# A change to a kernel

A Trainium2 kernel in raw Bass. Each change is traced through the code before it is run; then its result is given, and at the end why.

## The inputs

From the reference program:

~~~python
D_MODEL = 1024
BATCH = 1
SEQ = 256
DEPTH = 2
GRID_W = 64
CTX_LEN = 256
N_EVEN = (DEPTH + 1) // 2
N_ODD = DEPTH // 2
EPS = 1e-6
ROPE_HEAD_DIM = 64
ROPE_FREQS = ROPE_HEAD_DIM // 4
ROPE_BASE = 10000.0
SC_WIDTH = D_MODEL // 2
DA_HEADS = 4
DA_HEAD_DIM = ROPE_HEAD_DIM
DA_V_DIM = 2 * DA_HEAD_DIM
DA_QK_WIDTH = DA_HEADS * 2 * DA_HEAD_DIM
DA_WIDTH = DA_HEADS * DA_V_DIM
Q_BLOCK = 128
EVEN_SPLITS = (SC_WIDTH, 2 * SC_WIDTH, 3 * SC_WIDTH, 3 * SC_WIDTH + DA_QK_WIDTH, 3 * SC_WIDTH + 2 * DA_QK_WIDTH)
EVEN_IN = 3 * SC_WIDTH + 2 * DA_QK_WIDTH + DA_WIDTH
EVEN_OUT = SC_WIDTH + DA_WIDTH
POOL_WINDOWS = (2, 4, 8, 16)
POOL_RADII = tuple(w // 2 for w in POOL_WINDOWS)
POOL_GROUPS = 4
POOL_WIDTH = D_MODEL // 2
POOL_GROUP_DIM = POOL_WIDTH // POOL_GROUPS
RET_HEADS = 4
RET_QK_DIM = ROPE_HEAD_DIM
RET_V_DIM = 2 * RET_QK_DIM
RET_QK_WIDTH = RET_HEADS * RET_QK_DIM
RET_WIDTH = RET_HEADS * RET_V_DIM
RET_CHUNK = 128
ODD_OUT = POOL_WIDTH + RET_WIDTH
TOP_K = 4
def setup_inputs(seed=0):
    out = dict(first_inputs(seed))
    for name, value in second_inputs(seed + 1).items():
        if name != "x":
            out[name + "_2"] = value
    return out
def setup_inputs(seed=0):
    import zlib
    import numpy as np
    out = dict(_drawn_inputs(seed))
    spreads = {}
    factors = {'da_q_norm': 5.52,
     'da_k_norm': 4.811,
     'da_lq1': 7.666,
     'da_lk1': 8.0,
     'da_lq2': 6.449,
     'da_lk2': 8.0,
     'da_subln_g': 2.728,
     'pool_scale': 3.641,
     'ret_gn_g': 6.269,
     'ffn_conv_b': 8.0,
     'g_post_mix_2': 2.937,
     'attn_norm_w_2': 2.945,
     'hgrn_lb_2': 3.703,
     'hgrn_norm_w_2': 6.402,
     'g_post_ffn_2': 4.393,
     'b_router_2': 4.231,
     'b_gu_2': 8.0,
     'b_down_2': 8.0}
    for name, (base, spread) in spreads.items():
        noise = np.random.default_rng([zlib.crc32(name.encode()), seed]).standard_normal(out[name].shape)
        drawn = base * np.exp(spread * noise) if base else spread * noise
        out[name] = __import__('jax').numpy.asarray(drawn.astype(out[name].dtype))
    for name, factor in factors.items():
        out[name] = (out[name] * factor).astype(out[name].dtype)
    return out
~~~

## The kernel

This version passes the check below. Parts that the changes do not touch are left out, as marked.

~~~python
from contextlib import ExitStack
import numpy as np
import concourse.bass as bass
from concourse import mybir
ALU = mybir.AluOpType
ACT = mybir.ActivationFunctionType
AX = mybir.AxisListType
F32 = mybir.dt.float32
I32 = mybir.dt.int32
P = 128
D = 1024
DC = D // P
S = 256
T2 = 512
FFN = 2816
FC = FFN // P
EPS = 1e-6
LAM0 = 0.2
NE = 32
# ... lines 20 to 25 stand in the diff
HC = 32
VEC = [("cin", 16), ("c2", 8), ("mod_b0", 48), ("n1_0", 8), ("n2_0", 8), ("scw", 12), ("qg", 1), ("kg", 1),
       ("lq1", 1), ("lk1", 1), ("lq2", 1), ("lk2", 1), ("subln", 1), ("hlb", 8),
       ("mod_b1", 48), ("mod_b2", 48), ("n1_1", 8), ("n2_1", 8),
       ("pscale", 4), ("decf", 4), ("decb", 4), ("gng", 1),
       ("fcw_0", 66), ("fcw_1", 66), ("fcb_0", 22), ("fcb_1", 22),
       ("gpm", 8), ("gqm", 8), ("anw", 4), ("hnw", 4), ("gpf", 8), ("gqf", 8),
       ("bgu", 512), ("bdn", 256)]
TAB = [("ones", 256), ("eps", 1), ("ident", 128), ("bd64", 128), ("rot", 128), ("cos", 256), ("sin", 256),
       ("tri", 128), ("hmask", 128), ("rbase", 256), ("iota", 2 * CAP), ("bidx", MAXB + 1),
       ("hreset", 256), ("fold4", NE), ("fold", 64)]
LATE = [("lncnt", 512), ("invc", 1024)]
def offsets(spec):
    at, out = 0, {}
    for name, n in spec:
        out[name] = (at, n)
        at += n
    return out, at
VOFF, NV = offsets(VEC)
TOFF, NT = offsets(TAB)
VLATE, TLATE = VOFF["mod_b1"][0], TOFF["tri"][0]
def tables():
# ... lines 48 to 66 left out
    q = np.arange(S)
    d = q[:, None] - q[None]
    cnt = ((d >= 0) & (d <= 128)).astype(np.float32) + ((d >= 0) & (d % 4 == 0)) + ((d >= 0) & (d % 16 == 0))
    cnt = cnt.reshape(2, P, S).transpose(1, 0, 2)
    t["lncnt"] = np.where(cnt > 0, np.log(np.maximum(cnt, 1.0)), -1e30).reshape(P, -1)
    t["rbase"] = q[None] - p[:, None]
    invc = np.stack([1.0 / (np.minimum(q + r + 1, S) - np.maximum(q - r, 0)) for r in (1, 2, 4, 8)])
    t["invc"] = np.broadcast_to(invc.reshape(1, -1), (P, 4 * S))
    t["iota"] = np.broadcast_to(np.arange(2 * CAP) % CAP, (P, 2 * CAP))
    t["bidx"] = np.broadcast_to(np.arange(MAXB + 1), (P, MAXB + 1))
    t["hreset"] = np.broadcast_to((q % HC != 0), (P, S))
    t["eps"] = np.full((P, 1), EPS)
    t["fold4"] = p[:, None] % NE == np.arange(NE)[None]
    t["fold"] = p[:, None] % 64 == np.arange(64)[None]
    return [np.ascontiguousarray(np.concatenate([np.asarray(t[n], np.float32).reshape(P, w) for n, w in spec], axis=1))
            for spec in (TAB, LATE)]
def program(nc, xin, vec, tab, late, brouter, mod_w, ev_w_in, ev_w_out, od_w_in, od_w_out, pool_w,
            ffn_w_up, ffn_w_down, w_ada, w_in2, w_out2, w_router, w_gu, w_down, out):
    with ExitStack() as ctx:
        def sb(name, shape, dt=F32):
# ... lines 87 to 97 stand in the diff
        gsc = sb("gsc", [P, 6, DC, 2])
        cs = sb("cs", [P, DC, 32])
        sel = sb("sel", [P, 64])
        sm = sb("sm", [P, 128])
        brow = sb("brow", [1, NE])
        rows = sb("rows", [P, 2, 256])
        topi = sb("topi", [P, 8], mybir.dt.uint32)
        wr = sb("wr", [P, DC, NE])
        itab = rows.rearrange("p a b -> p (a b)")[:, 0:3 * (MAXB + 1)].bitcast(I32).rearrange("p (r b) -> p r b", r=3)
        bank = [ctx.enter_context(nc.psum_tensor(f"bank{i}", [P, 512], F32)) for i in range(8)]
        def V(name, a=0, b=None):
            at, n = VOFF[name]
            return vecs[:, at + a:at + (n if b is None else b)]
        def V1(name, i=0):
            return V(name, i, i + 1)
        def C(name, a=0, b=None):
            at, n = TOFF[name]
            return tabs[:, at + a:at + (n if b is None else b)]
        ident, ones, bd64, rotm = C("ident"), C("ones", 0, P), C("bd64"), C("rot")
        def late_row(i):
            return xT[:, i, S:T2]
        lncnt, invc = [[late_row(i) for i in r] for r in (range(2, 4), range(4, 8))]
        def Qh(h):
            return big[:, h, :]
        def Kh(h):
            return big[:, 4 + h, :]
        def Vt(tt):
            return big[:, 8 + tt, :]
        def Yc(j):
            return big[:, 12 + j, :]
        def Oh(h):
            return big[:, 16 + h, :]
        bank_full = [sem(f"bank_full{i}") for i in range(8)]
        bank_free = [sem(f"bank_free{i}") for i in range(8)]
        w_full = [sem(f"w_full{i}") for i in range(RING)]
        w_used = sem("w_used")
        names = {}
        def G(name):
            if name not in names:
                names[name] = sem(name)
            return names[name]
# ... lines 139 to 142 left out
        places = []
        ring_now = [RING]
        ring_use = [[0, -1] for _ in range(RING)]
        def place():
            i = min(range(ring_now[0]), key=lambda i: ring_use[i][1])
            uses, last = ring_use[i]
            ring_use[i] = [uses + 1, len(places)]
            places.append((i, uses, last))
            return i, uses
        def full(eng, key):
            b, n = turn[key]
            eng.wait_ge(bank_full[b], n + 1)
            return bank[b]
# ... lines 156 to 188 left out
        CAT2 = [half(32 + i) for i in range(8)]
        OA = QA
        OA_ALL = big[:, 0:2, :].rearrange("p a (b s) -> p (a b) s", s=S)
        OR = KA
        Y2 = [half(i) for i in range(8)]
        YF = CAT2
        KDT = [half(40), half(46)]
        AM = [half(41), half(47)]
        ST = [[big[:, 21 + n // 4, P * (n % 4):P * (n % 4) + P] for n in range(8)],
              [hT[:, 4 + n // 2, S + P * (n % 2):S + P * (n % 2) + P] for n in range(8)]]
        def a2_heads(tiles, u):
            qt, hs = A2[u]
            q0 = 64 * (hs[0] % 2)
            return tiles[q0:q0 + 64, hs[0] // 2:hs[0] // 2 + len(hs), P * qt:P * qt + P]
        def a2_turned(c):
            return (0, 1, 2, 3) if c < 2 else (0, 1, 4, 5)
        def a2_stat(u):
            return sm[:, 8 * (u % 4):8 * (u % 4) + 8]
        def DECAY(h):
            return sm[:, 64 + 8 * h:72 + 8 * h]
# ... lines 209 to 215 stand in the diff
        GL = big[:, 6, :]
        LI = big[:, 7, :]
        SI = big[:, 8, :]
        AV = big[:, 9, :]
        AC = big[:, 10, :]
# ... lines 221 to 228 stand in the diff
        posn = big[:, 13, 0:64].rearrange("p (t e) -> p t e", t=2)
        gate = big[:, 13, 64:128].rearrange("p (t e) -> p t e", t=2)
        offt = big[:, 13, 128:128 + MAXB + 1]
        lg = big[:, 13, 192:256].rearrange("p (t e) -> p t e", t=2)
        lr = big[:, 13, 256:320].rearrange("p (t e) -> p t e", t=2)
        msk = big[:, 13, 320:384].rearrange("p (t e) -> p t e", t=2)
        cum = big[:, 13, 384:416]
        rt = big[:, 13, 416:512]
        le = big[:, 14, 0:NE]
        le2 = big[:, 14, NE:2 * NE]
        col = big[:, 14, 2 * NE:2 * NE + 3]
        diag = big[:, 15, 0:2 * (MAXB + 1)]
        LP = GL[:, 0:S]
        pgain = sm[:, 112:120]
        NPAIR = FC
        HSUM = [wring[:, NARROW + i // 2, 1024 * (i % 2):1024 * (i % 2) + 1024].rearrange("p (k s) -> p k s", k=4)
                for i in range(4)]
        WSUM = [wring[:, NARROW + 2 + i, :].rearrange("p (t k n) -> p t k n", t=4, k=4) for i in range(2)]
        PART = [[wring[:, NARROW + 4, 768 * i + S * x:768 * i + S * x + S] for x in range(3)] for i in range(2)]
        COUT = [tmp[:, 4:6, :], big[:, 22:24, :]]
        PRODUCTS = {}
        order = 0
        for i in range(NPAIR + 1):
            for name in (("first", "t4", "t2", "t1", "b21", "t3") if i == 0 else
                         ("first", "b22", "t2", "t1", "b21", "t3", "t4")):
# ... lines 254 to 259 left out
        PAIR_SLOT = {}
        SUMMED = [(0, 5)] + [(1, part) for part in range(5)] + [(2, 1), (2, 2)]
        at_half = [wring[:, NARROW + i // 2, D * (i % 2):D * (i % 2) + D] for i in range(10)]
        MODW = at_half[0:3]
        LATEW, LATE_SUM = [wring[:, 9, 0:D], wring[:, 9, D:], wring[:, 10, 0:D]], [wring[:, 11, 0:D], wring[:, 11, D:]]
        ACC = [at_half[6:8], at_half[3:5], at_half[5:7], at_half[7:8], at_half[8:9], at_half[9:10],
# ... lines 266 to 272 left out
        MOE = {}
# ... lines 274 to 277 left out
        def _(pe):
            pending = [0]
            def mm(o, l, r, start, stop, inc=None):
                ins = pe.matmul(o, l, r, start=start, stop=stop, skip_group_check=True)
                if inc is not None:
                    ins.then_inc(inc, 1)
                elif pending[0]:
# ... lines 285 to 287 left out
            def claim(key, b=None):
                if b is None:
# ... lines 290 to 296 left out
            def slot(src):
                stream.append(src)
                i, uses = place()
                pe.wait_ge(w_full[i], 16 * (uses + 1))
                return wring[:, i, :]
# ... lines 302 to 324 left out
            def modulation(m, part):
                w = (mod_w[0], mod_w[1], w_ada[0])[m].rearrange("(p t) n -> p t n", t=8)
                bk, fl = claim(("mr", m, part), 7)
                for s in range(4):
                    ws = slot((w[:, 2 * s:2 * s + 2, D * part:D * part + D], 2048)).rearrange("p (k n) -> p k n", k=2)
                    for k in range(2):
                        t = 2 * s + k
                        for g in range(4):
                            mm(bk[32 * g:32 * g + 32, 0:256], cs[:, t, :], ws[:, k, 256 * g:256 * g + 256],
                               t == 0, t == 7, fl if t == 7 and g == 3 else None)
                    done()
            def reduce(m, part):
                i = SUMMED.index((m, part))
                ws = ACC[i]
# ... lines 339 to 342 left out
                for x, acc in enumerate(ws):
                    last = x == len(ws) - 1
# ... lines 345 to 348 left out
            def turn_rows(m, part):
                freed(pe, ("mr", m, part))
                bk, fl = claim(("mod", m, part), 6 if m == 0 or (m == 1 and part % 2 == 0) else 7)
                for i in range(2):
                    ins = pe.transpose(bk[:, P * i:P * i + P], rows[:, part % 2, P * i:P * i + P], ident)
                ins.then_inc(fl, 1)
            def project(keys, src, n, T, wait=True, first=0, tok0=0):
                ws = slot(src).rearrange("p (k n) -> p k n", k=8)
                for cc, key in enumerate(keys):
                    bk, fl = claim(key)
                    for k in range(DC):
                        if wait:
                            hwait(n, k)
                        mm(bk[:, 0:T], ws[:, k, P * cc:P * cc + P], hT[:, k, tok0:tok0 + T],
                           k == 0, k == DC - 1, fl if k == DC - 1 else None)
                done()
            def project_rows(tag, w, c0, n, tiles, cols=range(2)):
                for s in cols:
                    ws = slot(colsrc(w, c0 + 256 * s)).rearrange("p (k n) -> p k n", k=8)
                    for tt in tiles:
                        bk, fl = claim((tag, s, tt))
                        for k in range(DC):
                            hwait(n, k)
                            mm(bk[:, 0:256], hT[:, k, P * tt:P * tt + P], ws[:, k, :],
                               k == 0, k == DC - 1, fl if k == DC - 1 else None)
                    done()
            def contract(tag, w, srcs, T, waits, behind=None, between=None):
                ng = (len(srcs) + 7) // 8
                for pair in range(4):
                    b2 = [claim((tag, 2 * pair + cc)) for cc in range(2)]
                    for g in range(ng):
                        k0, k1 = 8 * g, min(8 * g + 8, len(srcs))
                        ws = slot(colsrc(w, 256 * pair, 256, k0, k1)).rearrange("p (k n) -> p k n", n=256)
                        for cc in range(2):
                            for k in range(k0, k1):
# ... lines 384 to 386 left out
                                mm(b2[cc][0][:, 0:T], ws[:, k - k0, P * cc:P * cc + P], srcs[k],
# ... lines 388 to 393 left out
            def ffn_seven(l, T):
# ... lines 395 to 400 left out
                def weights(ws, kh, nh):
                    return [ws[:, 4 * kh + k, P * nh:P * nh + P] for k in range(4)]
# ... lines 403 to 414 left out
                for i in range(NPAIR):
# ... lines 416 to 428 left out
                    product(i, "first", x0, weights(own[i], 0, 0), moving(0, 0), True)
# ... lines 430 to 448 left out
                PAIR_SLOT["down", l] = len(places)
# ... lines 450 to 478 left out
                ring_now[0] = RING
                PAIR_SLOT["back", l] = len(places) - 1
                for i in range(NARROW, RING):
# ... lines 482 to 538 left out
            def fill(u, held):
                ws = held.rearrange("p (k n) -> p k n", k=8)
                if u < 4:
                    bk, fl = claim(("v0", 1, u))
                    for k in range(DC):
                        mm(bk[:, 0:256], hT[:, k, P * u:P * u + P], ws[:, k, :], k == 0, k == DC - 1,
                           fl if k == DC - 1 else None)
                else:
                    part, j = FILL[u]
                    bk, fl = claim(("g", part, j))
                    for k in range(DC):
                        mm(bk[:, :], ws[:, k, P * (j % 2):P * (j % 2) + P], hT[:, k, :], k == 0, k == DC - 1,
                           fl if k == DC - 1 else None)
            for u in range(len(UNITS) + 2):
                if u < len(UNITS):
# ... lines 554 to 556 left out
                    elif u >= 4 and u % 2 == 0:
# ... lines 558 to 569 left out
            PAIR_SLOT["out"] = len(places)
            PAIR_SLOT["free"] = max(ring_use[i][1] for i in range(NARROW, RING)) + 1
# ... lines 572 to 617 left out
            ws = slot((pool_w[0].rearrange("g c d -> c g d"), 512))
            for g in range(4):
                pe.wait_ge(G("pooled"), g + 1)
                bk, fl = claim(("pw", g))
                mm(bk[:, 0:S], ws[:, P * g:P * g + P], RCAT[g], True, True, fl)
# ... lines 623 to 626 left out
            PAIR_SLOT["free_late"] = max(ring_use[i][1] for i in range(NARROW, RING)) + 1
# ... lines 628 to 658 left out
            def a_pv(pair):
# ... lines 660 to 663 left out
                for i in range(len(hs)):
                    for kt in range(qt + 1):
                        for u, (bk, fl) in zip(pair, bks):
                            h = A2[u][1][i]
                            q0 = 64 * (h % 2)
                            at = P * (i * (qt + 1) + kt)
                            last = i == len(hs) - 1 and kt == qt
                            mm(bk[q0:q0 + 64, P * i:P * i + P], VA[kt][:, 64 * h:64 * h + 64],
                               tmp[:, 4 + u % 2, at:at + P], i == 0 and kt == 0, last, fl if last else None)
# ... lines 673 to 733 left out
            contract("wo2", w_out2[0], CAT2, S, lambda k: pe.wait_ge(G("cat2"), k + 1))
            stat("post", ones, [hT[:, c, 0:S] for c in range(DC)], lambda c: freed(pe, ("wo2", c)))
# ... lines 736 to 766 left out
            turn_rows(2, 5)
            pe.wait_ge(G("mask"), 2)
            for tt in range(2):
                bk, fl = claim(("rank", tt))
                mm(bk[:, 0:NE], C("tri"), msk[:, tt, :], True, tt == 0, fl if tt == 0 else None)
                if tt:
                    mm(bk[:, 0:NE], ones, msk[:, 0, :], False, True, fl)
            bk, fl = claim("count")
            for tt in range(2):
                mm(bk[:, 0:NE], ones, msk[:, tt, :], tt == 0, tt == 1, fl if tt else None)
            turn_h2(1)
            pe.wait_ge(G("diag"), 1)
            bk, fl = claim("tab")
            mm(bk[:, 0:2 * (MAXB + 1)], ones, diag, True, True, fl)
            pe.wait_ge(G("gates"), 1)
            bk, fl = claim("gt")
            for tt in range(2):
                for r in range(4):
                    ins = mm(bk[NE * r:NE * r + NE, P * tt:P * tt + P], gate[:, tt, :], ident, tt == 0, tt == 1)
            ins.then_inc(fl, 1)
            base = len(stream)
# ... lines 788 to 796 stand in the diff
                if inc is not None:
                    ins.then_inc(inc, 1)
            def halves(bk, i):
                return bk[CAP * i:CAP * i + CAP, :]
            def kchunk(x, k):
                at = P * (k % 4) + CAP * (k // 4)
                return x[:, at:at + CAP]
            def gather(sels, inc):
                pe.wait_ge(G("m_sel"), sels)
                for tt in range(2):
                    for i in range(2):
                        last = tt == 1 and i == 1
                        xmm(halves(bank[7], i), SEL[:, tt, :], H2[:, tt, T2 * i:T2 * i + T2], tt == 0, tt == 1,
                            G("m_rows") if last else inc if (tt == 0 and i == 0) else None)
            def flip(dst, src, n, inc):
                for c in range(n):
                    ins = pe.transpose(dst[:, P * c:P * c + P], src[:, P * c:P * c + P], ident)
                ins.then_inc(inc, 1)
            def turn_act(hf):
                for c in (2 * hf, 2 * hf + 1):
                    at = 256 * (c // 2) + c % 2
                    ins = pe.transpose(bank[6 + c // 2][:, P * c:P * c + P], AV[:, at:at + 255:2], ident)
                    if c % 2:
                        ins.then_inc(G("m_at"), 1)
            def token_ids(sels, inc):
                pe.wait_ge(G("m_sel"), sels)
                for tt in range(2):
                    xmm(bank[7][0:1, 0:CAP], IDS[:, tt:tt + 1], SEL[:, tt, :], tt == 0, tt == 1,
                        G("m_rows") if tt else inc)
            def bias():
# ... lines 827 to 835 stand in the diff
                            inc = G("m_glu") if q == 1 else G("m_lin")
                        elif t < 7 and q == 3:
                            inc = G("moe_used")
                        elif t == 0 and q == 0:
                            inc = first
                        xmm(halves(bank[4 + q // 2], q % 2), kchunk(XG, t), ws[:, T2 * q:T2 * q + T2], False, t == 7, inc)
            def down(e, n, ss=range(4)):
# ... lines 843 to 849 stand in the diff
                            last = j == 1 and i == 1
                            xmm(halves(bank[6], i), kchunk(AC, k), ws[:, j, T2 * i:T2 * i + T2], k == 0, k == 7,
                                (G("m_y") if s == 3 else G("moe_used")) if last else None)
            def scatter(inc=None, halfway=None):
                for c4 in range(4):
                    if c4 == 2 and halfway:
                        halfway()
                    for i in range(2):
                        c = 4 * i + c4
                        xmm(bank[c // 2][:, S * (c % 2):S * (c % 2) + S],
                            YK[CAP * i:CAP * i + CAP, P * c4:P * c4 + P], SGT[CAP * i:CAP * i + CAP, :],
                            False, False, inc if c == 7 else None)
            for b in range(4, 8):
                pe.wait_ge(bank_free[b], turns[b])
            freed(pe, "bg")
            pe.wait_ge(G("tables"), 2)
            gather(1, None)
            nblk = pe.value_load(itab[0:1, 2, MAXB:MAXB + 1], min_val=NE, max_val=MAXB - 1)
            pe.wait_ge(G("m_rows_out"), 1)
            flip(bank[7], XS, 4, G("m_x"))
# ... lines 870 to 872 left out
            gate_up(range(8), 0)
            gather(2, G("moe_used"))
            freed(pe, "bd")
            freed(pe, "gt")
            accs = [claim(("acc", r), r)[0] for r in range(4)]
            for i in range(2):
                for r in range(4):
                    of = slice(NE * r, NE * r + NE)
                    xmm(accs[r][:, S * i:S * i + S], BD[of, P * i:P * i + P], GT[of, :], i == 0, True)
            pe.wait_ge(G("m_act"), 1)
            turn_act(0)
            pe.wait_ge(G("m_rows_out"), 2)
            flip(bank[7], XS, 4, G("m_x"))
            pe.wait_ge(G("m_xg"), 2)
            turn_act(1)
            pe.wait_ge(G("m_lin_in"), 1)
            pe.wait_ge(G("m_oh"), 2)
            bias()
            down(0, 1, range(2))
            token_ids(3, None)
            down(0, 1, range(2, 4))
# ... lines 894 to 903 stand in the diff
                    pe.wait_ge(G("m_oh"), b + 2)
                    pe.wait_ge(G("m_lin_in"), b + 1)
                pe.wait_ge(G("m_yk"), b)
                scatter(None, banks_read)
                bias()
                pe.wait_ge(G("m_act"), b + 1)
                turn_act(0)
                pe.wait_ge(G("m_tok"), b + 1)
                turn_act(1)
                down(e, b + 1)
            pe.wait_ge(G("m_xg"), nblk + 1)
            pe.wait_ge(G("m_gs"), nblk)
            flip(bank[7], SGS.rearrange("p t s -> p (t s)"), 2, G("m_gt"))
            pe.wait_ge(G("m_sgt"), nblk)
            pe.wait_ge(G("m_yk"), nblk)
            scatter(G("moe_done"))
            pe.wait_ge(G("m_lin_in"), nblk)
            for n, c in enumerate((0, 1, 2, 3, 6, 7, 4, 5)):
                if c < 6:
                    pe.wait_ge(G("fin_sq_act"), c + 1)
# ... lines 924 to 927 left out
        def _(act):
            chain = [0]
            def link(ins):
                chain[0] += 1
                ins.then_inc(G("act_chain"), 1)
                act.wait_ge(G("act_chain"), chain[0])
# ... lines 934 to 967 left out
            def ffn_seven(l, T):
                half = T // 2
                for i in range(NPAIR + 1):
                    if i < NPAIR:
                        act.wait_ge(G(f"st_prod{l}"), PRODUCTS[i, "first"])
# ... lines 973 to 998 left out
            def take_rows(m, part):
# ... lines 1000 to 1003 left out
                release(A(rows[:, part % 2, :], bk[:, 0:256], ACT.Copy), ("mr", m, part))
# ... lines 1005 to 1229 left out
            for c in range(DC):
                bk = full(act, ("wo2", c))
                A(Y2[c], bk[:, 0:S], ACT.Copy, scale=pgain[:, c:c + 1])
                release(A(hT[:, c, 0:S], bk[:, 0:S], ACT.Square), ("wo2", c))
# ... lines 1234 to 1253 left out
            def take_rows_x(n):
                act.wait_ge(G("m_rows"), n)
                A(XS, bank[7][:, :], ACT.Copy).then_inc(G("m_rows_out"), 1)
            def take_columns(n):
                act.wait_ge(G("m_xn"), n - 2)
                act.wait_ge(G("m_lin"), n - 1)
                A(XG, XN, ACT.Copy).then_inc(G("m_xg"), 1)
# ... lines 1261 to 1263 left out
            def take_act(n):
                for hf in range(2):
                    act.wait_ge(G("m_at"), 2 * n + hf - 1)
# ... lines 1267 to 1271 left out
            nblk = act.value_load(itab[0:1, 2, MAXB:MAXB + 1], min_val=NE, max_val=MAXB - 1)
# ... lines 1273 to 1276 left out
            with act.Fori(1, nblk) as b:
# ... lines 1278 to 1290 left out
        def _(dve):
            chain = [0]
            v = dve
            def link(ins):
                chain[0] += 1
                ins.then_inc(G("dve_chain"), 1)
                dve.wait_ge(G("dve_chain"), chain[0])
            def TT(o, a, b, op):
                return v.tensor_tensor(o, a, b, op)
            def TS(o, a, s1, s2, op0, op1=None):
                return v.tensor_scalar(o, a, s1, s2, op0, op1) if op1 is not None else v.tensor_scalar(o, a, s1, None, op0)
# ... lines 1302 to 1333 left out
            def accumulate(m, part, ts=range(8)):
                i = SUMMED.index((m, part))
                for t in ts:
# ... lines 1337 to 1353 left out
            def weight_sums(l, i):
                at, uses, last = places[PAIR_SLOT[l, i]]
                ws = wring[:, at, :].rearrange("p (k n) -> p k n", k=8)
                b11, b12, b21, b22 = ws[:, 0:4, 0:P], ws[:, 0:4, P:], ws[:, 4:8, 0:P], ws[:, 4:8, P:]
                t1, t2, t3, t4 = (WSUM[i % 2][:, t] for t in range(4))
                dve.wait_ge(w_full[at], 16 * (uses + 1))
# ... lines 1360 to 1502 left out
            def conv_gates(part, j):
# ... lines 1504 to 1513 left out
                elif part == 0:
# ... lines 1515 to 1638 left out
            def hgrn_states(h):
# ... lines 1640 to 1643 left out
                for tt in range(2):
                    ins = v.copy_predicated(am[:, P * tt:P * tt + P], C("hmask").bitcast(I32), bk[:, P * tt:P * tt + P])
# ... lines 1646 to 1697 left out
            for tt in range(2):
# ... lines 1699 to 1705 left out
                link(TS(msk[:, tt, :], C("iota", 0, NE), idxf[:, 0:1], None, ALU.is_equal))
                for i in range(1, 4):
                    ins = STT(msk[:, tt, :], C("iota", 0, NE), idxf[:, i:i + 1], msk[:, tt, :], ALU.is_equal, ADD)
# ... lines 1709 to 1720 left out
            bk = full(dve, "count")
            link(TS(nb, bk[:, 0:NE], float(CAP), 1.0, ALU.is_gt, ADD))
            for i in range(2, 4):
                ins = STT(nb, bk[:, 0:NE], float(CAP * i), nb, ALU.is_gt, ADD)
                if i == 2:
                    link(ins)
            release(ins, "count")
            freed(dve, "count")
# ... lines 1729 to 1733 left out
            link(v.tensor_reduce(col[:, 1:2], le2, AX.X, ALU.max))
            TS(col[:, 0:1], col[:, 0:1], float(NE - 1), None, ALU.min)
            link(TS(col[:, 2:3], col[:, 1:2], minus_p, -float(CAP), ADD, MUL))
            TS(diag[:, 0:MAXB + 1], C("ident", 0, MAXB + 1), col[:, 0:1], None, MUL)
            link(TS(diag[:, MAXB + 1:], C("ident", 0, MAXB + 1), col[:, 2:3], None, MUL))
            TS(sm[:, 126:127], sm[:, 32:33], 1.0, None, MUL).then_inc(G("diag"), 1)
            for tt in range(2):
                TS(IDS[:, tt:tt + 1], minus_p, -1.0, float(P * tt), MUL, ADD)
            TS(itab[:, 1, 0:NE], cum, -1.0, None, ADD)
            link(v.tensor_copy(itab[:, 2, MAXB:MAXB + 1], cum[:, NE - 1:NE]))
            TS(sm[:, 123:124], sm[:, 32:33], 1.0, None, MUL).then_inc(G("tables"), 1)
            for tt in range(2):
                dve.wait_ge(G("gate_exp"), tt + 1)
                link(v.tensor_tensor_reduce(out=gate[:, tt, :], in0=rt[:, 32 * tt:32 * tt + 32], in1=msk[:, tt, :],
                                            scale=1.0, scalar=0.0, op0=MUL, op1=ADD,
                                            accum_out=sm[:, 106 + tt:107 + tt]))
                link(v.reciprocal(sm[:, 108 + tt:109 + tt], sm[:, 106 + tt:107 + tt]))
                link(TS(gate[:, tt, :], gate[:, tt, :], sm[:, 108 + tt:109 + tt], None, MUL))
            TS(sm[:, 125:126], sm[:, 32:33], 1.0, None, MUL).then_inc(G("gates"), 1)
            bk = full(dve, "tab")
# ... lines 1754 to 1759 stand in the diff
                    ins = TS(SEL[:, tt, :], C("iota", 0, CAP), offt[:, bass.ds(b, 1)], posn[:, tt, bass.ds(e, 1)], ADD,
                             ALU.is_equal)
                ins.then_inc(G("m_sel"), 1)
            def one_hot(e):
                one = C("fold").rearrange("p (l e) -> p l e", l=2)[:, :, bass.ds(e, 1)]
                v.tensor_copy(OH, one.to_broadcast([P, 2, CAP])).then_inc(G("m_oh"), 1)
            def gselect(e, b, n):
                for tt in range(2):
                    ins = TS(SGS[:, tt, :], C("iota"), offt[:, bass.ds(b, 1)], posn[:, tt, bass.ds(e, 1)], ADD,
                             ALU.is_equal)
                ins.then_inc(G("m_gs_raw"), 1)
                dve.wait_ge(G("m_gs_raw"), n)
                for tt in range(2):
                    ins = TS(SGS[:, tt, :], SGS[:, tt, :], gate[:, tt, bass.ds(e, 1)], None, MUL)
                ins.then_inc(G("m_gs"), 1)
            def take_x(n):
                dve.wait_ge(G("m_x"), n)
                v.tensor_copy(XG, bank[7][:, :]).then_inc(G("m_xg"), 1)
            def activate(n, e):
                dve.wait_ge(G("m_glu"), n)
                TS(GL, bank[4][:, :], 7.0, None, ALU.min).then_inc(G("m_glu_in"), 1)
                one_hot(e)
                dve.wait_ge(G("m_lin"), n)
                TS(LI, bank[5][:, :], 7.0, -7.0, ALU.min, ALU.max).then_inc(G("m_lin_in"), 1)
                dve.wait_ge(G("m_glu_in"), n)
                dve.wait_ge(G("m_lin_in"), n)
                STT(LI, LI, 1.0, GL, ADD, MUL).then_inc(G("m_prod"), 1)
                dve.wait_ge(G("m_prod"), n)
                dve.wait_ge(G("m_sig"), n)
                TT(AV, LI, SI, MUL).then_inc(G("m_act"), 1)
            def take_ids(n, held):
                dve.wait_ge(G("m_rows"), n + 1)
                if held is not None:
                    dve.wait_ge(G("m_xn"), held)
                v.tensor_copy(ITOK[0:1, :], bank[7][0:1, 0:CAP]).then_inc(G("m_tok"), 1)
# ... lines 1795 to 1800 stand in the diff
            select(0, 0)
            e1 = dve.value_load(itab[0:1, 0, 1:2], min_val=0, max_val=NE - 1)
            dve.wait_ge(G("m_rows"), 1)
            select(e1, 1)
            take_x(1)
            activate(1, e1)
            e2 = dve.value_load(itab[0:1, 0, 2:3], min_val=0, max_val=NE - 1)
            dve.wait_ge(G("m_rows"), 2)
            select(e2, 2)
# ... lines 1810 to 1815 stand in the diff
                take_y(b)
                gselect(ep, b - 1, b)
                dve.wait_ge(G("m_rows"), b + 2)
                select(es, b + 2)
                activate(b + 1, en)
                take_ids(b + 2, b)
            fgain = sm[:, 112:120]
            TT(fgain, V("gqf"), modv[:, 2, 40:48, 0], MUL)
            el = dve.value_load(itab[0:1, 0, bass.ds(nblk - 1, 1)], min_val=0, max_val=NE - 1)
            gselect(el, nblk - 1, nblk)
            take_y(nblk)
            dve.wait_ge(G("moe_done"), 1)
            link(v.tensor_copy(big[:, 19, :], bank[3][:, :]))
            y = big[:, 19, :].rearrange("p (c s) -> p c s", s=S)
            TT(hT[:, 6:8, 0:S], y, y, MUL).then_inc(G("fin_sq_dve"), 1)
            dve.wait_ge(G("fin_rstd"), 1)
            for c in range(DC):
                ins = STT(YF[c], bank[c // 2][:, S * (c % 2):S * (c % 2) + S], fgain[:, c:c + 1], tmp[:, 0, 0:S], MUL, MUL)
                if c < DC - 1:
                    ins.then_inc(G("y_final"), 1)
# ... lines 1836 to 1839 left out
        def _(pool):
            source = hT.rearrange("p (i c) t -> p i c t", i=2)
            target = XN.rearrange("p (c i s) -> p i c s", c=4, i=2)
            pool.wait_ge(G("tables"), 2)
            nblk = pool.value_load(itab[0:1, 2, MAXB:MAXB + 1], min_val=NE, max_val=MAXB - 1)
            with pool.Fori(1, nblk) as b:
                pool.wait_ge(G("m_tok"), b)
                pool.wait_ge(G("m_xg"), b + 1)
                pool.tensor_tensor(PACE, IDS[0:1, 0:1], IDS[0:1, 1:2], ALU.add)
                for g in range(CAP // 16):
                    _, toks = nc.values_load_multi_w_load_instructions(
                        ITOK[0:1, 16 * g:16 * g + 16], engines=[pool.engine], min_val=0, max_val=S - 1,
                        skip_runtime_bounds_check_because="each is 0 or the number of one token, below S")
                    for i, t in enumerate(toks):
                        s = 16 * g + i
                        ins = pool.tensor_copy(target[:, :, :, s:s + 1], source[:, :, :, bass.ds(t, 1)])
                ins.then_inc(G("m_xn"), 1)
            for c in range(DC - 1):
                pool.wait_ge(G("y_final"), c + 1)
                pool.tensor_tensor(xT[:, c, 0:S], xT[:, c, 0:S], YF[c], ALU.add).then_inc(G("x_final"), 1)
        @block.sync
# ... lines 1861 to 1871 stand in the diff
                    sp.wait_ge(w_used, min(last + 1, n))
                if last == PAIR_SLOT["back", 0]:
                    for part in range(5):
                        full(sp, ("mr", 1, part))
                if last == PAIR_SLOT["back", 1]:
                    full(sp, ("mr", 2, 1))
                    full(sp, ("mr", 2, 2))
            def load_mod(n):
                m, part = SUMMED[n // 8]
                t = n % 8
                if n == 0:
                    sp.wait_ge(w_used, PAIR_SLOT["free"])
                if n == 8:
                    sp.wait_ge(G("st_prod0"), PRODUCTS[NPAIR - 1, "b22"])
                    sp.wait_ge(G("st_out0"), NPAIR)
                if n == 48:
                    sp.wait_ge(G("st_prod1"), PRODUCTS[NPAIR - 1, "b22"])
                    sp.wait_ge(G("st_out1"), NPAIR)
                if n >= 3:
                    sp.wait_ge(G("mod_acc"), summed[n - 2])
                w = (mod_w[0], mod_w[1], w_ada[0])[m].rearrange("(p t) n -> p t n", t=8)
                sp.dma_start(mod_tile(n), w[:, t, D * part:D * part + D]).then_inc(G(f"modw_in{n % 3}"), 16)
            at = PAIR_SLOT["down", 0] + NARROW - 1
            beside = {PAIR_SLOT["out"] + NARROW - 1: range(0, 8), at: range(8, 16), at + 1: range(16, 28),
                      at + 2: range(28, 38), at + 3: range(38, 48), PAIR_SLOT["down", 1] + NARROW - 1: range(48, 56),
                      PAIR_SLOT["down", 1] + NARROW: range(56, 64)}
            for n, (src, w) in enumerate(stream):
                wait_free(n)
                load(n, src, w)
                for k in beside.get(n, ()):
                    load_mod(k)
            def expert(s, e):
                if s < GUC:
                    return w_gu[0, e, P * s:P * s + P, :]
# ... lines 1906 to 1921 stand in the diff
            sp.wait_ge(G("stored"), 16 * DC)
def columns(a):
    return np.asarray(a).reshape(-1, P).T
def kernel(**inputs):
    import concourse.bacc as _bacc
    from concourse.bass_utils import run_bass_kernel_spmd as _run
    i = {k: np.asarray(a) for k, a in inputs.items()}
    packed = {
        "cin": np.stack([i["c"][0].reshape(P, 8), i["c_ctx"].reshape(P, 8)], axis=2).reshape(P, 16),
        "c2": i["c_2"][0].reshape(P, 8),
        "mod_b0": columns(i["mod_b"][0]), "mod_b1": columns(i["mod_b"][1]), "mod_b2": columns(i["b_ada_2"][0]),
        "n1_0": columns(i["norm1_g"][0]), "n2_0": columns(i["norm2_g"][0]),
        "n1_1": columns(i["norm1_g"][1]), "n2_1": columns(i["norm2_g"][1]),
        "scw": columns(i["sc_conv_w"][0]),
        "qg": np.tile(i["da_q_norm"][0], 2)[:, None], "kg": np.tile(i["da_k_norm"][0], 2)[:, None],
        "lq1": np.tile(i["da_lq1"][0], 2)[:, None], "lk1": np.tile(i["da_lk1"][0], 2)[:, None],
        "lq2": np.tile(i["da_lq2"][0], 2)[:, None], "lk2": np.tile(i["da_lk2"][0], 2)[:, None],
        "subln": columns(i["da_subln_g"][0]), "pscale": columns(i["pool_scale"][0]),
        "decf": np.tile(i["ret_decay_f"], (P, 1)), "decb": np.tile(i["ret_decay_b"], (P, 1)),
        "gng": columns(i["ret_gn_g"][0]),
# ... lines 1942 to 1964 left out
~~~

## The check

Each version is built for the chip and then run in the instruction-level simulator with its race detector on. The run must end, and the outputs must be finite and agree with the reference within bounds. A version can fail by a data race, a semaphore race, a deadlock, NaN or inf, wrong values, a read of memory that it has not written, or a refusal by the build. The simulator fills memory that was never written with NaN and refuses most reads of bytes that still belong to an earlier tile.

## Change 1, to the kernel above

~~~diff
--- before.py
+++ after.py
@@ -20,6 +20,7 @@
 CAP = 64
 MAXB = S * 4 // CAP + NE
 RING = 12
+STAGED = 4
 NARROW = 7
 SLOT = 2048
 GUC = 8
@@ -87,11 +88,13 @@
             return ctx.enter_context(nc.sbuf_tensor(name, shape, dt))
         def sem(name):
             return ctx.enter_context(nc.semaphore(name))
-        wring = sb("wring", [P, RING, SLOT])
+        arena = sb("arena", [P, RING * SLOT + 30 * T2])
+        wring = arena[:, 0:RING * SLOT].rearrange("p (r n) -> p r n", n=SLOT)
         xT = sb("xT", [P, DC, T2])
         hT = sb("hT", [P, DC, T2])
-        big = sb("big", [P, 24, T2])
-        tmp = sb("tmp", [P, 6, T2])
+        big_at, tmp_at = RING * SLOT, RING * SLOT + 24 * T2
+        big = arena[:, big_at:tmp_at].rearrange("p (r n) -> p r n", n=T2)
+        tmp = arena[:, tmp_at:tmp_at + 6 * T2].rearrange("p (r n) -> p r n", n=T2)
         vecs = sb("vecs", [P, NV])
         tabs = sb("tabs", [P, NT])
         modv = sb("modv", [P, 3, 48, 2])
@@ -209,7 +212,7 @@
         H2 = big[:, 0:4, :].rearrange("p a b -> p (a b)").rearrange("p (t d) -> p t d", t=2)
         XS = big[:, 4, :]
         XG = big[:, 5, :]
-        XN = big[:, 20, :]
+        XN = big[:, 4, :]
         IDS = big[:, 14, 2 * NE + 4:2 * NE + 6]
         PACE = big[0:1, 14, 2 * NE + 6:2 * NE + 7]
         ITOK = rows.rearrange("p a b -> p (a b)")[:, 512 - CAP:512].bitcast(I32)
@@ -221,8 +224,11 @@
         YK = big[:, 11, :]
         SGT = big[:, 12, 0:S]
         SEL = big[:, 12, S:S + 2 * CAP].rearrange("p (t s) -> p t s", t=2)
-        SGS = big[:, 23, 0:4 * CAP].rearrange("p (t s) -> p t s", t=2)
-        OH = big[:, 23, 4 * CAP:6 * CAP].rearrange("p (l s) -> p l s", l=2)
+        SGS = big[:, 15, 0:4 * CAP].rearrange("p (t s) -> p t s", t=2)
+        OH = big[:, 15, 4 * CAP:6 * CAP].rearrange("p (l s) -> p l s", l=2)
+        STAGE_AT = [big_at + 16 * T2, big_at + 20 * T2, big_at, tmp_at + 2 * T2]
+        STAGE = [arena[:, at:at + SLOT] for at in STAGE_AT]
+        stage_full = [sem(f"stage_full{j}") for j in range(STAGED)]
         BG = tmp[:, 1, :]
         BD = tmp[:, 2, 0:S]
         GT = tmp[:, 4, 0:S]
@@ -788,9 +794,14 @@
             MOE["slot0"] = base
             for s in range(RING):
                 place()
-            def wslot(s, e):
+            def wslot(s, e, b):
                 i, uses, last = places[base + s]
-                pe.wait_ge(w_full[i], e * 16 + 16 * (uses + 1))
+                if s >= STAGED:
+                    pe.wait_ge(w_full[i], e * 16 + 16 * (uses + 1))
+                elif b is None:
+                    pe.wait_ge(stage_full[s], 16)
+                else:
+                    pe.wait_ge(G("m_staged"), b * STAGED + (s + 1 - STAGED))
                 return wring[:, i, :]
             def xmm(o, l, r, start, stop, inc=None):
                 ins = pe.matmul(o, l, r, start=start, stop=stop, skip_group_check=True)
@@ -827,9 +838,9 @@
                 for hf, i in ((0, 0), (1, 1), (0, 1), (1, 0)):
                     rows_of = slice(64 * hf, 64 * hf + 64)
                     xmm(halves(bank[4 + hf], i), OH[rows_of, i, :], BG[rows_of, :], True, False)
-            def gate_up(ts, e, first=None):
+            def gate_up(ts, e, b=None, first=None):
                 for t in ts:
-                    ws = wslot(t, e)
+                    ws = wslot(t, e, b)
                     for q in range(4):
                         inc = None
                         if t == 7 and q % 2:
@@ -843,7 +854,7 @@
                 for s in ss:
                     if s < 2:
                         pe.wait_ge(G("m_ac"), 2 * n + s - 1)
-                    ws = wslot(GUC + s, e).rearrange("p (j n) -> p j n", j=2)
+                    ws = wslot(GUC + s, e, None).rearrange("p (j n) -> p j n", j=2)
                     for j in range(2):
                         k = 2 * s + j
                         for i in range(2):
@@ -894,10 +905,10 @@
             with pe.Fori(1, nblk) as b:
                 e = pe.value_load(itab[0:1, 0, bass.ds(b, 1)], min_val=0, max_val=NE - 1)
                 pe.wait_ge(G("m_xg"), b + 1)
-                gate_up(range(2), e, G("moe_used"))
+                gate_up(range(6), e, b, G("moe_used"))
                 pe.wait_ge(G("m_gs"), b)
                 flip(bank[7], SGS.rearrange("p t s -> p (t s)"), 2, G("m_gt"))
-                gate_up(range(2, 8), e)
+                gate_up(range(6, 8), e, b)
                 pe.wait_ge(G("m_sgt"), b)
                 token_ids(b + 3, G("moe_used"))
                 def banks_read():
@@ -1754,6 +1765,7 @@
             v.tensor_copy(itab[:, 0, :], bk[:, 0:MAXB + 1])
             release(v.tensor_copy(offt, bk[:, MAXB + 1:2 * (MAXB + 1)]), "tab")
             freed(dve, "tab")
+            link(TS(itab[:, 2, 0:MAXB], offt[:, 0:MAXB], 0.0, None, ALU.is_equal))
             TS(sm[:, 124:125], sm[:, 32:33], 1.0, None, MUL).then_inc(G("tables"), 1)
             def select(e, b):
                 for tt in range(2):
@@ -1795,6 +1807,12 @@
             def take_y(n):
                 dve.wait_ge(G("m_y"), n)
                 v.tensor_copy(YK, bank[6][:, :]).then_inc(G("m_yk"), 1)
+            def stage(e, fresh):
+                for j in range(STAGED):
+                    i = places[MOE["slot0"] + j][0]
+                    dve.wait_ge(stage_full[j], e * 16 + 16)
+                    v.tensor_copy(wring[:, i, :], arena[:, bass.ds(fresh * (STAGE_AT[j] - SLOT * i) + SLOT * i, SLOT)]
+                                  ).then_inc(G("m_staged"), 1)
             dve.wait_ge(G("tables"), 2)
             nblk = dve.value_load(itab[0:1, 2, MAXB:MAXB + 1], min_val=NE, max_val=MAXB - 1)
             one_hot(0)
@@ -1810,6 +1828,9 @@
             take_x(2)
             take_ids(2, None)
             with dve.Fori(1, nblk) as b:
+                eb = dve.value_load(itab[0:1, 0, bass.ds(b, 1)], min_val=0, max_val=NE - 1)
+                fresh = dve.value_load(itab[0:1, 2, bass.ds(b, 1)], min_val=0, max_val=1)
+                stage(eb, fresh)
                 ep = dve.value_load(itab[0:1, 0, bass.ds(b - 1, 1)], min_val=0, max_val=NE - 1)
                 en = dve.value_load(itab[0:1, 0, bass.ds(b + 1, 1)], min_val=0, max_val=NE - 1)
                 es = dve.value_load(itab[0:1, 0, bass.ds(b + 2, 1)], min_val=0, max_val=NE - 1)
@@ -1861,11 +1882,11 @@
         def _(sp):
             sp.dma_start(xT[:, :, :], xin).then_inc(G("x_loaded"), 16)
             n0 = MOE["slot0"]
-            def load(n, src, w):
+            def load(n, src, w, landed=None):
                 i = places[n][0]
                 sp.dma_start(wring[:, i, 0:w] if len(src.shape) == 2 else
                              wring[:, i, 0:w].rearrange("p (k n) -> p k n", k=src.shape[1]),
-                             src).then_inc(w_full[i], 16)
+                             src).then_inc(landed or w_full[i], 16)
             def wait_free(n):
                 i, uses, last = places[n]
                 if last >= 0:
@@ -1906,16 +1927,38 @@
                 return w_down[0, e, 256 * (s - GUC):256 * (s - GUC) + 256, :].rearrange("(p j) n -> p j n", p=P)
             for s in range(RING):
                 wait_free(n0 + s)
-                load(n0 + s, expert(s, 0), SLOT)
+                load(n0 + s, expert(s, 0), SLOT, stage_full[s] if s < STAGED else None)
+            def source(s, e):
+                if s < GUC:
+                    return w_gu[0, bass.ds(e, 1), P * s:P * s + P, :].rearrange("a p n -> p (a n)")
+                return w_down[0, bass.ds(e, 1), 256 * (s - GUC):256 * (s - GUC) + 256, :].rearrange(
+                    "a (p j) n -> p j (a n)", p=P)
+            def load_stage(j, src):
+                sp.dma_start(STAGE[j], src).then_inc(stage_full[j], 16)
+            full(sp, ("wo2", 7))
+            load_stage(0, expert(0, 1))
+            load_stage(1, expert(1, 1))
             sp.wait_ge(G("tables"), 1)
-            with sp.Fori(1, NE) as e:
+            c = sp.value_load(itab[0:1, 1, 0:1], min_val=0, max_val=MAXB - 2)
+            for s in range(STAGED, GUC):
+                sp.wait_ge(G("moe_used"), c * RING + (s + 1))
+                load(n0 + s, expert(s, 1), SLOT)
+            sp.wait_ge(G("m_rows"), 2)
+            load_stage(2, expert(2, 1))
+            sp.wait_ge(G("m_at"), 1)
+            load_stage(3, expert(3, 1))
+            for s in range(GUC, RING):
+                sp.wait_ge(G("moe_used"), c * RING + (s + 1))
+                load(n0 + s, expert(s, 1), SLOT)
+            with sp.Fori(2, NE) as e:
+                past = sp.value_load(itab[0:1, 1, bass.ds(e - 2, 1)], min_val=0, max_val=MAXB - 2)
                 c = sp.value_load(itab[0:1, 1, bass.ds(e - 1, 1)], min_val=0, max_val=MAXB - 2)
-                for s in range(RING):
+                for s in range(STAGED):
+                    sp.wait_ge(G("m_staged"), past * STAGED + (s + 1))
+                    load_stage(s, source(s, e))
+                for s in range(STAGED, RING):
                     sp.wait_ge(G("moe_used"), c * RING + (s + 1))
-                    src = (w_gu[0, bass.ds(e, 1), P * s:P * s + P, :].rearrange("a p n -> p (a n)") if s < GUC else
-                           w_down[0, bass.ds(e, 1), 256 * (s - GUC):256 * (s - GUC) + 256, :].rearrange(
-                               "a (p j) n -> p j (a n)", p=P))
-                    load(n0 + s, src, SLOT)
+                    load(n0 + s, source(s, e), SLOT)
             for c in range(DC):
                 sp.wait_ge(G("x_final") if c < DC - 1 else G("x_last"), c + 1 if c < DC - 1 else 1)
                 sp.dma_start(out[P * c:P * c + P, :], xT[:, c, 0:S]).then_inc(G("stored"), 16)
~~~

### Trace

1. The hunks, in order.
 - `STAGED = 4`.
 - `arena` holds `wring`, `big` and `tmp`, with the same total size.
 - `XN` moves from `big` row 20 to row 4, where `XS` is.
 - `SGS` and `OH` move from row 23 to row 15. `STAGE_AT` names `big` 16-19, `big` 20-23, `big` 0-3 and `tmp` 2-5. Four semaphores `stage_full` are added.
 - `wslot` gains `b`. Slots 0-3 wait on `stage_full` for block 0 and on `m_staged` in the loop.
 - `gate_up` gains `b`, and `down` passes None.
 - The loop's `SGS` flip moves from after t=1 to after t=5.
 - `itab` row 2 columns 0..47 receive `offt == 0`.
 - DVE gains `stage`, called at the top of each loop trip with `eb` and `fresh`.
 - SP: `load` gains `landed`. Expert 0 slots 0-3 signal `stage_full`. Expert 1 is peeled, and the loop starts at 2.

2. Is the arena in range? 12*2048 + 30*512 = 39936 floats. `big_at` = 24576 and `tmp_at` = 36864. `STAGE_AT[3]` = 37888, which ends at 39936, exactly the end. The copy's source start is `SLOT*i` when `fresh` is 0 and `STAGE_AT[j]` when it is 1, both inside. With 0 the source equals the destination element for element, which is not a partial overlap.

3. Does `fresh` mean the first block of an expert? `col[:, 2:3]` is (start - p) * -64, so after the `tab` product `offt[b]` = 64*(b - start), and it is zero only on the first block. `link` orders the write before `tables` reaches 2, and DVE waits `tables` 2. `nblk` stands at column MAXB = 48, outside the write.

4. Can `XN` overwrite a live `XS`? Pool's first trip waits `m_xg >= 2`. The second `m_xg` is `take_x(2)`, after `m_x` 2, the flip that read `XS`. ACT wrote that `XS` before `m_rows_out` 2, so the reuse is ordered.

5. `diag` occupies row 15 columns 0..97. `one_hot(0)` (columns 256..383) and `gselect` (0..255) run after `tables` 2, hence after `full(dve, "tab")`, by which time the PE has read `diag`.

6. Does the DVE copy overwrite a ring slot under the PE? At trip b=1, `activate(1, e1)` has already waited `m_lin >= 1`, the last gate-up matmul of block 0. At trip b=5 the previous trip's `activate(5, en)` waited `m_lin` 5, the end of block 4. Matmuls complete in order, so slots 0-3 are idle. In the other direction, the PE at block 1, s=0 waits 1*4 + (0+1-4) = 1, and at s=3 waits 4. For b=5 these are 17 and 20. The copies give exactly those values.

7. Can a stage be refilled while DVE reads it? For e=2, `past` is expert 0's last block, say 0. SP waits `m_staged >= 1` for stage 0, which is the copy at block 1, expert 1's first. With `past` = 1 the wait is 5, block 2's copy. The last expert 31 has at least one block, because `nb` starts from 1, so DVE waits `stage_full >= 512` before the finale writes row 19 and `YF`.

8. Deadlock with the peeled expert 1? If expert 0 has two blocks, c=1 and SP waits `moe_used >= 12+5..12+8` before it fills stages 2 and 3. Block 1 has `eb` = 0, which needs only 16 in `stage_full`, already given by expert 0. It can finish without expert 1. Per block `moe_used` still counts 7 (t<7), 1 at `gather` or `token_ids`, 3 in `down` and 1 from the next `first`: 12. No cycle shows up.

9. Do the stages overlay live data?
 - Stage 2 is `H2`. `m_rows` 2 comes from the last matmul of the second gather, the last printed reader.
 - Stage 3 covers `BD` and `GT`. `m_at` 1 comes from `turn_act(0)`, later in PE order than the `accs` matmuls that read both.
 - Stage 0 is `CAT2`, and `full(sp, ("wo2", 7))` follows the contraction's last matmul.
 - Stage 1, rows 20-23, held `KDT`, `AM` and `ST[0]`. Their last users are in left-out lines, so they are not judged.

10. The counts on `stage_full`: how many DMAs can be in flight on one of them? The setup loop issues `load(n0 + s, expert(s, 0), SLOT, stage_full[s] ...)` for s=0..3, the destination being ring slots. Then SP does `full(sp, ("wo2", 7))` and `load_stage(0, expert(0, 1))`, `load_stage(1, expert(1, 1))`, each with `.then_inc(stage_full[j], 16)`. Does anything between them make SP see expert 0's load landed? `wait_free` concerns `w_used`, the PE's earlier use of ring slots. `wo2` is a matmul on older weights. Neither depends on expert 0's slot 0 or slot 1 having arrived. Both DMAs may therefore be outstanding on `stage_full[0]`, and likewise on `stage_full[1]`.

11. The wait they meet is `pe.wait_ge(stage_full[s], 16)` for block 0. The Trainium skill's DMA page says that each of up to 16 engines adds its own +1 as it finishes, that completion is not FIFO per issuing engine, and that with two DMAs in flight on one semaphore a wait can pass on the later one's increments before the first has landed. Example: expert 0's load has 14 of 16 and expert 1's has 2. The count is 16 and the PE reads `wring` slot 0 with two engines' partitions missing. Issue order on SP does not close this.

12. Do stages 2 and 3 share the fault? SP waits `m_rows` 2 and `m_at` 1 first. Both follow `gate_up(range(8), 0)`, where the PE has already passed `stage_full[2]` and `stage_full[3]` at 16. Those are closed. In the loop each reload follows DVE's `m_staged` for the previous fill, so the earlier 16 has been observed. A repeat block of expert e waits for a value DVE has already seen, which is harmless in data.

13. Did the earlier code have this overlap? Expert 1's load of a slot waited on `moe_used`, counted after the PE had consumed expert 0's slot, so one DMA at a time stood on each `w_full[i]`. The change removed that guard for stages 0 and 1 only, because their destination is separate while their semaphore is shared.

14. Weighing: layout, counts, copy order and liveness hold on the printed lines. The one open fault is the pair of unordered 16s on `stage_full[0]` and `stage_full[1]` before the PE's wait for 16. On a schedule where expert 0 lands early, values would be right, so a numerical failure is less likely than a report from the race detector. The forecast is a semaphore race at block 0's first weight wait. Doubt remains over whether the detector treats two DMAs from one issuing engine as ordered.

Verdict before the run: it fails with a semaphore race (chance of passing: 35 in 100).

### Result

The version failed with a semaphore race.

~~~text
SemaphoreRace: PE (I-4461) waits for semaphore $129 stage_full0 >= 16, which can be met by SP (I-9960) (incremented it to 16) and also by SP (I-9984) (incremented it to 32): on hardware the wait may pass after either.
~~~

## Trying a fix

Steps 10 and 11 found it: the 16 and 32 on `stage_full0` are the expert 0 and expert 1 loads. The repair tried here lets SP see 16 on stages 0 and 1 before each refill; the waits of step 12 already do so for stages 2 and 3.

~~~diff
--- before.py
+++ after.py
@@ -1937,6 +1937,7 @@
                 sp.dma_start(STAGE[j], src).then_inc(stage_full[j], 16)
             full(sp, ("wo2", 7))
-            load_stage(0, expert(0, 1))
-            load_stage(1, expert(1, 1))
+            for j in range(2):
+                sp.wait_ge(stage_full[j], 16)
+                load_stage(j, expert(j, 1))
             sp.wait_ge(G("tables"), 1)
             c = sp.value_load(itab[0:1, 1, 0:1], min_val=0, max_val=MAXB - 2)
~~~

Each refill's increment is now ordered after the 16 that the PE's wait counts, and also after those that DVE counts on a repeat block of expert 0. The new waits need only DMAs that SP has already issued, so they add no cycle. The main risk is a hidden fault: the last users of rows 16 to 23 before stages 0 and 1 are partly in left-out lines, and a data race there could show next. Chance of passing: 77 in 100.

The patched version passed the check.

The run confirms the cure on `stage_full[0]` and `stage_full[1]` in the simulator; the patched version was not run on a chip. Each staged load of expert 1 now follows its own expert 0 load, which gives up the overlap of those loads. Moving both `load_stage` calls below `sp.wait_ge(G("m_rows"), 2)` would also order them, but was not run. The pass reported no data race on the rows that the forecast left open.

## Why change 1 failed

The rule is the simulator's: a wait for a count may not be meetable by a later increment, unless that increment is ordered after the wait or after the increments that it counted. Before the change, the wait on `moe_used` placed expert 1's load after PE had consumed the slot.

The fault is a real one on a chip: the Trainium skill's DMA page has engines finish separately, so PE could read slots 0 and 1 partly stale.

The trace in hindsight. The forecast of the trace was right, and steps 10 and 11 decided it. Step 12's last sentence is loose for expert 0: in the first repeat block of expert 0 DVE makes its own first wait on `stage_full[j]`, after PE, whose signals DVE has waited for, has waited for that 16. In the patched version that wait is safe too, because every expert 1 increment comes after the 16 that it counts. Step 9 left rows 20-23 open because of left-out lines, and its placing of `CAT2` uses `half`, which is not printed; step 3 relies on left-out lines for `le2`. The result settles step 14's doubt for this case: the detector does not treat the increments of these two SP loads, with no wait between them, as ordered. Step 8's two-block case still holds in the patched version, where expert 0 still signals `stage_full`.

To carry over. When a prefetch gets its own destination but signals the semaphore of the earlier load, check that the issuer has seen the earlier count, itself or through the consumer that waited for it; the wait that used to free the shared slot may have been the only thing ordering the two increments.
